# A change to a kernel

A Trainium2 kernel in raw Bass. Each change is traced through the code before it is run; then its result is given, and at the end why.

## The inputs

From the reference program:

~~~python
D_MODEL = 1024
BATCH = 1
SEQ = 2048
DEPTH = 1
DEC_BATCH = 8
DEC_SEQ = 16
PAST_LEN = 256
CHUNK = 64
LEFT_CHUNKS = 8
LEFT_CONTEXT = LEFT_CHUNKS * CHUNK
MIX_WIDTH = D_MODEL
HEAD_DIM = 64
ATT_WIDTH = MIX_WIDTH // 2
RWKV_WIDTH = MIX_WIDTH - ATT_WIDTH
ATT_HEADS = ATT_WIDTH // HEAD_DIM
RWKV_HEADS = RWKV_WIDTH // HEAD_DIM
MAX_REL_DIST = 128
DECAY_LORA = 64
ICLR_LORA = 64
RMS_EPS = 1e-6
GN_EPS = 64e-5
ATT_COLS = 4 * ATT_WIDTH
RWKV_SHIFT_COLS = 3 * RWKV_WIDTH + DECAY_LORA + ICLR_LORA
IN_COLS = ATT_COLS + RWKV_SHIFT_COLS + RWKV_WIDTH
kernel_name = 'hymba_chunkattn_rwkv7_stream_step'
F32 = jnp.float32
_drawn_inputs = setup_inputs
def setup_inputs(seed: int = 0) -> dict:
    key = jax.random.key(seed)
    ks = jax.random.split(key, 24)
    n = lambda i, shape: jax.random.normal(ks[i], shape, F32)
    win = min(LEFT_CONTEXT, PAST_LEN)
    return {
        'x_prompt': n(0, (BATCH, SEQ, D_MODEL)),
        'x_sample': n(1, (DEC_BATCH, DEC_SEQ, D_MODEL)),
        'cache_attn_k': n(2, (DEPTH, DEC_BATCH, ATT_HEADS, win, HEAD_DIM)),
        'cache_attn_v': n(3, (DEPTH, DEC_BATCH, ATT_HEADS, win, HEAD_DIM)),
        'state_rwkv_wkv': 0.1 * n(4, (DEPTH, DEC_BATCH, RWKV_HEADS, HEAD_DIM, HEAD_DIM)),
        'state_rwkv_shift': n(5, (DEPTH, DEC_BATCH, 1, RWKV_SHIFT_COLS)),
        'norm_gain': 1.0 + 0.05 * n(6, (DEPTH, D_MODEL)),
        'w_in': n(7, (DEPTH, D_MODEL, IN_COLS)) * D_MODEL ** -0.5,
        'q_norm_gain': 1.0 + 0.05 * n(8, (DEPTH, HEAD_DIM)),
        'k_norm_gain': 1.0 + 0.05 * n(9, (DEPTH, HEAD_DIM)),
        'rel_pos_bias': 0.1 * n(10, (DEPTH, ATT_HEADS, 2 * MAX_REL_DIST + 1)),
        'shift_mix': jax.random.uniform(ks[11], (DEPTH, RWKV_SHIFT_COLS), F32),
        'decay_base': jax.random.uniform(ks[12], (DEPTH, RWKV_WIDTH), F32, -6.0, -1.0),
        'decay_lora_up': 0.1 * n(13, (DEPTH, DECAY_LORA, RWKV_WIDTH)),
        'iclr_base': 0.1 * n(14, (DEPTH, RWKV_WIDTH)),
        'iclr_lora_up': n(15, (DEPTH, ICLR_LORA, RWKV_WIDTH)) * ICLR_LORA ** -0.5,
        'key_remove_scale': 0.85 + 0.05 * n(16, (DEPTH, RWKV_WIDTH)),
        'key_iclr_scale': 1.0 + 0.05 * n(17, (DEPTH, RWKV_WIDTH)),
        'bonus_scale': 0.1 * n(18, (DEPTH, RWKV_HEADS, HEAD_DIM)),
        'out_norm_gain': 1.0 + 0.05 * n(19, (DEPTH, RWKV_WIDTH)),
        'out_norm_bias': 0.01 * n(20, (DEPTH, RWKV_WIDTH)),
        'w_out': n(21, (DEPTH, MIX_WIDTH, D_MODEL)) * MIX_WIDTH ** -0.5,
    }
def setup_inputs(seed=0):
    import zlib
    import numpy as np
    out = dict(_drawn_inputs(seed))
    spreads = {}
    factors = {'q_norm_gain': 8.0, 'rel_pos_bias': 8.0, 'out_norm_gain': 3.085, 'out_norm_bias': 23.124}
    for name, (base, spread) in spreads.items():
        noise = np.random.default_rng([zlib.crc32(name.encode()), seed]).standard_normal(out[name].shape)
        drawn = base * np.exp(spread * noise) if base else spread * noise
        out[name] = __import__('jax').numpy.asarray(drawn.astype(out[name].dtype))
    for name, factor in factors.items():
        out[name] = (out[name] * factor).astype(out[name].dtype)
    return out
~~~

## The kernel

This version passes the check below. Parts that the changes do not touch are left out, as marked.

~~~python
import math
from contextlib import ExitStack
import concourse.bass as bass
from concourse import mybir
F32 = mybir.dt.float32
F32R = mybir.dt.float32r
ACT = mybir.ActivationFunctionType
ALU = mybir.AluOpType
AX_X = mybir.AxisListType.X
P = 128
D = 1024
KT = D // P
HD = 64
H = 8
PAIRS = H // 2
AW = H * HD
TILES = 16
DEC = TILES
NS, SL = 8, 16
# ... lines 20 to 25 left out
CH = 64
# ... lines 27 to 31 left out
def wait(eng, sem, value):
    if isinstance(value, int) and value <= 0:
        return
    eng.wait_ge(sem, value)
# ... lines 36 to 50 left out
AT_X, AT_W, AT_XT, AT_RAW, AT_TEMP = 0, 16384, 24576, 28672, 30720
AT_XS0, AT_CONSTS = AT_XT, AT_XT + SHIFT_COLS
AT_XS1, AT_PARAMS, AT_GATE_X = AT_W, AT_W + 2 * D, AT_W + 4 * D
AT_SPARE = AT_W + 4 * D - AW - P
SHIFT_W0, GT = 4, 4
SIZES = (4, 4, 3, 3, 3)
XS_BLOCKS, V_BLOCKS = (0, 1, 2, 3, 4, 5, 6, 7, 12), (8, 9, 10, 11)
XS_TILES = len(XS_BLOCKS)
# ... lines 59 to 62 left out
        at = 5 if g == 0 else 0
# ... lines 64 to 71 left out
class Shared:
    def __init__(self, nc, ctx):
        self.nc = nc
        self.base = (nc.sbuf_base + 31) // 32 * 32
        ctx.enter_context(nc.sbuf_tensor("slab", [P, SHARED_W], F32))
        def sem(name):
            return ctx.enter_context(nc.semaphore("n_" + name))
# ... lines 79 to 88 left out
        self.silu_ready, self.z_ready = sem("silu_ready"), sem("z_ready")
# ... lines 90 to 109 left out
def attention_phase(nc, io, shared):
    with ExitStack() as ctx:
        def sb(name, shape, dt=F32):
            return ctx.enter_context(nc.sbuf_tensor("a_" + name, shape, dt))
        held = []
        def sem(name):
            held.append(ctx.enter_context(nc.semaphore("a_" + name)))
            return held[-1]
        def bank(name, n=1):
            return ctx.enter_context(nc.psum_tensor("a_ps_" + name, [P, n * 512], F32))
# ... lines 120 to 124 left out
        def at(name, shape, word, dt=F32):
            return shared.place("a_" + name, shape, word, dt)
# ... lines 127 to 178 left out
        block = ctx.enter_context(nc.Block())
# ... lines 180 to 186 left out
        def _(sp):
# ... lines 188 to 206 left out
            def store_kv(t):
                rows = slice((t - 12) * P, (t - 11) * P)
# ... lines 209 to 541 left out
        def _(pe):
# ... lines 543 to 580 left out
            def scores(t, c):
# ... lines 582 to 589 left out
                def product(e, a, b, out):
                    half, r = slice(e * HD, (e + 1) * HD), ring(t, a)
# ... lines 592 to 670 left out
            weigh_values(TILES - 1, 2)
            turn_o(TILES - 2)
            turn_probs(TILES - 1, 3)
# ... lines 674 to 679 stand in the diff
    c = np.arange(P)[None, :]
    s = p % HD
    t = np.arange(HD)[None, :]
# ... lines 683 to 695 stand in the diff
PARAM_AT, PARAMS_W = {}, 0
for _name, _n in PARAMS:
    PARAM_AT[_name] = (PARAMS_W, _n)
# ... lines 699 to 704 left out
def rwkv_projection_phase(nc, io, shared):
    with ExitStack() as ctx:
        def sb(name, shape, dt=F32):
            return ctx.enter_context(nc.sbuf_tensor("j_" + name, shape, dt))
        held = []
        def sem(name):
            held.append(ctx.enter_context(nc.semaphore("j_" + name)))
            return held[-1]
        def at(name, shape, word, dt=F32):
            return shared.place("j_" + name, shape, word, dt)
# ... lines 715 to 736 left out
        ps = [ctx.enter_context(nc.psum_tensor(f"j_ps{i}", [P, GT * P], F32)) for i in range(2)]
# ... lines 738 to 747 left out
        block = ctx.enter_context(nc.Block())
# ... lines 749 to 780 left out
        def _(sp):
# ... lines 782 to 803 left out
            def store_v(t):
                sp.wait_ge(v_mixed, t + 1)
                for n in range(2):
                    tokens = slice(n * CH, (n + 1) * CH)
                    rows = v_raw[t % 2][tokens].rearrange("l (c g d) -> l c g d", g=2, d=HD)
                    for g in range(2):
                        sp.dma_start(io["v_tok"][t, g * CH:(g + 1) * CH, n * PAIRS * HD:(n + 1) * PAIRS * HD].rearrange("l (c d) -> l c d", d=HD),
                                     rows[:, :, g, :]).then_inc(v_stored, 16)
# ... lines 812 to 823 left out
            sp.dma_start(v_share[:], io["shift_v"][0:1, :].broadcast_to([P, AW])).then_inc(mix_loaded, 16)
# ... lines 825 to 1008 left out
        def _(pe):
            for g in range(GROUPS + 1):
                n = tiles_of(g)
                for q, m, c, a, j, i in units(g):
# ... lines 1013 to 1017 left out
                    if g == 0:
                        pe.wait_ge(w_lo_ready, 1 + W_ORDER.index(XS_BLOCKS[c] if c is not None else V_BLOCKS[-1]))
# ... lines 1020 to 1034 left out
    at = [next(r, None) for r in runs]
    while any(a is not None for a in at):
        i = min((a, i) for i, a in enumerate(at) if a is not None)[1]
        at[i] = next(runs[i], None)
def rwkv_phase(nc, io, shared):
    with ExitStack() as ctx:
        def sb(name, shape, dt=F32):
            return ctx.enter_context(nc.sbuf_tensor("r_" + name, shape, dt))
        held = []
        def sem(name):
            held.append(ctx.enter_context(nc.semaphore("r_" + name)))
            return held[-1]
# ... lines 1047 to 1051 left out
        PW = PAIRS * P
# ... lines 1053 to 1055 left out
        NCH = P // CH
        UNITS = NCH * PAIRS
        NB = NS // NCH
        def at(name, shape, word, dt=F32):
            return shared.place("r_" + name, shape, word, dt)
# ... lines 1061 to 1063 left out
        th = at("tanh", [HD, P], AT_SPARE + AW)
        TEMPS = ("sig", "acc", "inv_g", "a_gate", "kk", "kk_n", "fac", "kmod", "bmul", "rk", "bt", "kt", "w_mat")
        sig, acc, inv_g, a_gate, kk, kk_n, fac, kmod, bmul, rk, bt, kt, w_temp = (at(n, [P, PW], AT_TEMP + i * PW) for i, n in enumerate(TEMPS))
        kk_sq, first_kk_sq, first_run = sig, bt, kt
        kk_hi, kk_lo = at("kk_hi", [P, PW], AT_XS0 + XS_TILES * P, F32R), at("kk_lo", [P, PW], AT_XS1 + XS_TILES * P, F32R)
        head_sums = at("head_sums", [P, P], AT_XS1 + XS_TILES * P + PW, F32R)
        g_run = sb("g_run", [P, PAIRS, NS * (SL + 1)])
        late = sb("late", [P, 4 * NCH * PAIRS * 2 * CH])
        LATE = NCH * PAIRS * 2 * CH
        def second(i, part=0, parts=1):
            size = LATE // parts
            return late[:, i * LATE + part * size:i * LATE + (part + 1) * size]
        ar = [sb("ar", [P, PAIRS, NCH, 2, CH])[:], second(0).rearrange("p (c n k l) -> p c n k l", c=PAIRS, n=NCH, k=2)]
        g_last = sb2("g_last", [P, PAIRS, NS])
        v_tok, v_swap, k_swap, b_tok = (sb2(n, [P, UNITS, HD]) for n in ("v_tok", "v_swap", "k_swap", "b_tok"))
# ... lines 1079 to 1088 stand in the diff
        (w_hi, w_lo), (x_hi, x_lo), x_raw = shared.gate_w, shared.gate_x, shared.raw
        (out_hi, out_lo), z_gate, z_att, z = shared.out_w, shared.z_gate, shared.z_att, shared.z
        out_raw = x_raw + [at(f"out_raw{i}", [P, KT, P], AT_TEMP + (4 + i) * D) for i in range(2)]
        OUT_RAW = (0, 1, 0, 1, 2, 3, 0, 1)
        z_hi = [x_hi, at("z_hi1", [P, KT, P], AT_XS1, F32R)]
        z_lo = [x_lo, at("z_lo1", [P, KT, P], AT_XS1 + D, F32R)]
        gate_out = sb2("gate_out", [P, AW])
        y_tok, y_sq = sb("y_tok", [P, AW]), at("y_sq", [P, AW], AT_SPARE)
# ... lines 1097 to 1099 left out
        OF_AR = PAIRS * 2 * NB * CH
# ... lines 1101 to 1104 left out
        def bank(name):
            return ctx.enter_context(nc.psum_tensor("r_ps_" + name, [P, 512], F32))
        ps_job = [bank("job0"), bank("job1")]
        ps_level, ps_s = ctx.enter_context(nc.psum_tensor("r_ps_level", [P, NCH * 512], F32)), bank("s")
        ps_rhs, ps_y, ps_gate = bank("rhs"), bank("y"), bank("gate")
        def const(name, mode=None):
            at, n = CONST_AT[name if mode is None else f"{name}_{mode}"]
# ... lines 1112 to 1126 stand in the diff
        def bonus_scales(c):
            at = PARAM_AT["bonus_scale"][0] + c
            return params[:, at:at + 2]
        lora_w = param("lora")
        gn = param("out_norm").rearrange("p (j c d) -> p j c d", j=2, c=PAIRS)
        def spread(ap, n):
            return ap.rearrange("p (k o) -> p k o", o=1).broadcast_to([P, ap.shape[1], n])
        def repeated(ap, n):
            return ap.rearrange("p (o w) -> p o w", o=1).broadcast_to([P, n, ap.shape[1]])
        def c4(ap):
            return ap.rearrange("p (c n) -> p c n", c=PAIRS)
        def heads(ap):
            return ap.rearrange("p (h d) -> p h d", h=H)
        def pair_cols(c):
            return slice(c * P, (c + 1) * P)
        def half(i):
            return slice(i * HD, (i + 1) * HD)
        def unit(n, c):
            return n * PAIRS + c
        def cols(n, c):
            return slice(unit(n, c) * HD, (unit(n, c) + 1) * HD)
        def chunk(n):
            return slice(n * CH, (n + 1) * CH)
        def units_of(n):
            return slice(n * PAIRS, (n + 1) * PAIRS)
        def cols_of(n):
            return slice(n * PAIRS * HD, (n + 1) * PAIRS * HD)
# ... lines 1154 to 1156 left out
        gate_stored, w_hi_ready, w_lo_ready, x_hi_ready, x_lo_ready = sems2("gate_stored"), shared.gate_w_hi, shared.gate_w_lo, shared.gate_x_hi, shared.gate_x_lo
        set_up, run_ready, head_sums_ready = sem("set_up"), sem("run_ready"), sem("head_sums_ready")
        JOBS = ("decay", "iclr", "kk_sum", "k_tok", "b_tok", "B0", "B1", "K0", "K1", "bonus")
# ... lines 1160 to 1170 stand in the diff
        z_opened, z_gated, z_turned, z_hi_ready, z_lo_ready = sem("z_opened"), sem("z_gated"), sem("z_turned"), sem("z_hi_ready"), sem("z_lo_ready")
        y_summed, y_added = sem("y_summed"), sem("y_added")
        ar_masked, streams_read, v_masked, u_masked = sem("ar_masked"), sem("streams_read"), sem("v_masked"), sem("u_masked")
# ... lines 1174 to 1178 left out
        LEVELS = {"p": len(WIDTHS), "s": len(WIDTHS) - 2}
        LP = LEVELS["p"]
        LEVEL_AT, CHAIN_AT = 4.1, (20.5, 26.85)
        GRAM_AT = (25.05, 28.15)
        def place(name):
            for b, order in enumerate(JOB_ORDER):
                for i, (n, off) in enumerate(order):
                    if n == name:
                        return b, i, off
        def job_before(t, name):
            b, i, off = place(name)
# ... lines 1190 to 1210 left out
        def need(eng, t, *names):
            for n in names:
                eng.wait_ge(ready[n], t + 1)
# ... lines 1214 to 1270 left out
        block = ctx.enter_context(nc.Block())
        @block.sync
        def _(sp):
# ... lines 1274 to 1301 left out
            def load_go(n, gate_loaded, att_loaded):
                rows, b = slice(n * P, (n + 1) * P), n % 2
                sp.dma_start(z_gate[b][:].rearrange("p g n -> p (g n)"), io["gates"][rows, :]).then_inc(gate_loaded, 16)
                sp.dma_start(z_att[b][:, 0, :], io["o_att"][rows, :]).then_inc(att_loaded, 16)
# ... lines 1306 to 1383 left out
            def tail(t, u, mode):
                yield 24.8 if t < DEC - 2 else 20.5 if mode == "p" else 45.5 - LAST_TAIL
                need(sp, t, "out")
                for n in range(NCH):
                    rows = io["o_rwkv"][t * P + n * CH:t * P + (n + 1) * CH, :].rearrange("l (c g d) -> g l c d", g=2, d=HD)
# ... lines 1389 to 1406 left out
        def _(pool):
# ... lines 1408 to 1437 left out
                nc.gpsimd.tensor_tensor(c4(kmod[:]), xs[u][:, 4:8], c4(fac[:]), ALU.mult).then_inc(ready["kmod"], 1)
# ... lines 1439 to 1442 left out
                nc.gpsimd.tensor_tensor(c4(rk[:]), xs[u][:, 0:4], c4(kmod[:]), ALU.mult).then_inc(ready["rkr"], 1)
# ... lines 1444 to 1446 left out
                nc.gpsimd.tensor_tensor(bmul[:], kk_n[:], a_gate[:], ALU.mult).then_inc(ready["bmul"], 1)
# ... lines 1448 to 1451 left out
                nc.gpsimd.tensor_tensor(bm[u][:, :, 0, :], bm[u][:, :, 0, :], repeated(const("eye"), UNITS), ALU.add).then_inc(ready["a_eye"], 1)
            def back(t, u, mode):
                if mode == "s":
# ... lines 1455 to 1457 left out
                    for n in range(NCH):
                        yield (17, 28.2)[n]
                        pool.wait_ge(z_ready, LP * (t - 1) + LP)
# ... lines 1461 to 1463 left out
                        if n == 1:
                            yield 30
                            was_read(pool, t, "bonus")
                            nc.gpsimd.tensor_tensor(w_mat, v_tok[u][:], spread(bonus[u][:], HD), ALU.mult).then_inc(ready["v_bonus"], 1)
# ... lines 1468 to 1470 left out
                            nc.gpsimd.tensor_tensor(halves, halves, base, ALU.add).then_inc(ready["y_based"], 1)
# ... lines 1472 to 1474 left out
            def tail(t, u, mode):
# ... lines 1476 to 1494 left out
                nc.gpsimd.tensor_tensor(halves, halves, base, ALU.add).then_inc(ready["y_based"], 1)
                yield 18.3
                need(pool, t, "y_based", "v_bonus")
                nc.gpsimd.tensor_tensor(y_tok[:], y_tok[:], y_sq[:], ALU.add).then_inc(ready["out"], 1)
# ... lines 1499 to 1522 left out
        def _(act):
# ... lines 1524 to 1533 left out
            def mix(t, u, mode):
# ... lines 1535 to 1544 left out
                ps, read = written(act, t, "decay")
# ... lines 1546 to 1548 left out
                last.then_inc(read, 1)
                yield 18.2
                ps, read = written(act, t, "iclr")
# ... lines 1552 to 1554 left out
                last.then_inc(read, 1)
# ... lines 1556 to 1564 left out
                last.then_inc(ready["fac"], 1)
            def front(t, u, mode):
# ... lines 1567 to 1574 left out
                nc.scalar.activation(runs(g_run, mode)[:, :, :, 1:], by_run(c4(acc[:]), mode), ACT.Exp, scale=-KAPPA).then_inc(ready["g_run"], 1)
# ... lines 1576 to 1586 left out
                for name, buf in (("k_tok", k_swap), ("b_tok", b_tok)):
                    if name == "k_tok":
                        yield 14
                        ps, read = written(act, t, "bonus")
                        nc.scalar.activation(bonus[u][:], ps[:, 0:2 * UNITS].rearrange("p (m o) -> p m o", o=2)[:, :, 0], ACT.Copy).then_inc(read, 1)
                    yield {"k_tok": 22.9, "b_tok": 24.1}[name]
                    ps, read = written(act, t, name)
# ... lines 1594 to 1616 stand in the diff
                    nc.scalar.activation(rhs[:, units_of(n)].rearrange("p m d -> p (m d)"), ps_rhs[:, cols_of(n)], ACT.Copy).then_inc(rhs_ready, 1)
                    yield (23.7, 30)[n]
                    act.wait_ge(u_written, 2 * t + n + 1)
                    past(act, t, "ps_y")
                    nc.scalar.activation(u_tok[:, units_of(n)].rearrange("p m d -> p (m d)"), ps_u[:, cols_of(n)], ACT.Copy).then_inc(u_ready, 1)
# ... lines 1622 to 1631 left out
            def split_x(t):
                act.wait_ge(gate_x_loaded[t % 2], 16 * (t // 2 + 1))
                wait(act, x_hi_read, t)
                for i in range(2):
                    ks = slice(4 * i, 4 * i + 4)
                    nc.scalar.activation(x_hi[:, ks, :], x_raw[t % 2][:, ks, :], ACT.Copy).then_inc(x_hi_ready, 1)
            def copy_gates(t, j):
# ... lines 1639 to 1642 left out
                nc.scalar.activation(gate_out[j][:], ps_gate[:], ACT.Copy).then_inc(gate_copied, 1)
            def split_w(k):
# ... lines 1645 to 1650 left out
                nc.scalar.activation(out_hi[:, k, :], out_raw[b][:].rearrange("p k n -> p (k n)"), ACT.Copy).then_inc(shared.out_w_hi, 1)
            def open_gates(n, loaded, opened):
                act.wait_ge(loaded, 48 if loaded is go_loaded[n % 2] else 16)
# ... lines 1654 to 1672 left out
            def first_gates(t, u, mode):
# ... lines 1674 to 1676 left out
                for i in FIRST_SPLITS[t]:
# ... lines 1678 to 1680 left out
                    nc.scalar.activation(w_hi[:, j, ks, :], gate_block(x_raw[i % 2][:]), ACT.Copy).then_inc(w_hi_ready, 1)
# ... lines 1682 to 1685 left out
            def out(t, u, mode):
                def round_z(n, i):
                    act.wait_ge(z_turned, 2 * n + i + 1)
                    nc.scalar.activation(z_hi[n][:, 4 * i:4 * i + 4, :].rearrange("p k n -> p (k n)"), ps_job[i][:], ACT.Copy).then_inc(z_hi_ready, 1)
# ... lines 1690 to 1705 left out
                for i in range(2):
# ... lines 1707 to 1709 left out
                    nc.scalar.activation(x_hi[:, 4 * i:4 * i + 4, :].rearrange("p k n -> p (k n)"), ps_job[1][:], ACT.Copy).then_inc(shared.z_first_hi, 1)
# ... lines 1711 to 1715 left out
        @block.vector
        def _(dve):
            dve.wait_ge(set_up, 5)
            def bound_norm(t):
                ps, read = written(dve, t, "kk_sum")
                past(dve, t, "ahat", "bmul")
                nc.vector.tensor_scalar(kk_n[:], ps[:], 1e-24, None, ALU.max).then_inc(read, 1)
            def first_mix():
                yield 14.5
                need(dve, 0, "kk_hi", "kk_sq")
                nc.vector.tensor_tensor(kk_lo[:], first_kk_sq[:], kk_hi[:].bitcast(F32), ALU.subtract).then_inc(ready["kk_lo"], 1)
                yield 14.6
                dve.wait_ge(run_ready, 2)
                was_read(dve, 0, "decay")
                nc.vector.tensor_tensor_scan(acc[:], first_run[:], sig[:], 0.0, ALU.mult, ALU.add).then_inc(ready["acc"], 1)
                dve.wait_ge(shared.consts_loaded, 16)
                nc.vector.tensor_copy(head_sums[:], const("head_ones")).then_inc(head_sums_ready, 1)
                yield 32.45
                bound_norm(0)
            def mix(t, u, mode):
                if t == 0:
# ... lines 1737 to 1741 left out
                nc.vector.tensor_tensor_scan(acc[:], const("run", mode), sig[:], 0.0, ALU.mult, ALU.add).then_inc(ready["acc"], 1)
# ... lines 1743 to 1746 left out
            def scaled(u, kind, x, shifted, mode):
                g = runs(g_run, mode)
                size = CH if mode == "p" else SL
# ... lines 1750 to 1756 left out
            def front(t, u, mode):
# ... lines 1758 to 1770 left out
                scaled(u, 0, c4(kk_n[:]), True, mode).then_inc(ready["ahat"], 1)
                yield 10.4
                r_arrived(dve, t, u)
                scaled(u, 1, xs[u][:, 0:4], False, mode).then_inc(ready["rhat"], 1)
                yield 13.6
                need(dve, t, "bmul", "inv_g")
                was_written(dve, t, "B1")
                nc.vector.scalar_tensor_tensor(out=bt[:], in0=bmul[:], scalar=-1.0, in1=inv_g[:], op0=ALU.mult,
                                               op1=ALU.mult).then_inc(ready["bt"], 1)
                yield 17.7
                need(dve, t, "kmod")
                was_written(dve, t, "K1")
                nc.vector.tensor_tensor(kt[:], kmod[:], inv_g[:], ALU.mult).then_inc(ready["kt"], 1)
                yield 17.8
                wait(dve, state_ready, 2 * (t - 1))
                k = NCH if mode == "p" else NS
                nc.vector.tensor_copy(g_last[u][:, :, 0:k], runs(g_run, mode)[:, :, :, CH if mode == "p" else SL]).then_inc(ready["g_last"], 1)
                wait(dve, ready["ps_y"], t - 1)
# ... lines 1789 to 1804 stand in the diff
                                        ALU.mult).then_inc(state_ready, 1)
# ... lines 1806 to 1824 stand in the diff
                        dve.wait_ge(s_written, 2 * t + n + 1)
                        need(dve, t, "g_last")
                        nc.vector.tensor_tensor(state[:], state[:], ps_s[:, cols_of(n)].rearrange("p (c d) -> p c d", c=PAIRS),
                                                ALU.add).then_inc(s_added, 1)
                        if n == 0:
                            decay_state(t, u, n)
                else:
                    yield LEVEL_AT * 3
                    need(dve, t, "ahat", "rhat")
                    need(dve, t - 1, "ps_y")
                    stream_cols = const("stream_cols").rearrange("p (o b l) -> p o b l", o=1, b=NB).broadcast_to([P, 2, NB, CH])
                    for n in range(NCH):
# ... lines 1837 to 1856 left out
            def tail(t, u, mode):
# ... lines 1858 to 1860 left out
                nc.vector.tensor_reduce(y_sum, heads(ps_y[:]), AX_X, ALU.add).then_inc(ready["y_sum"], 1)
                need(dve, t, "y_sum")
                wait(dve, o_stored, 64 * t)
                nc.vector.scalar_tensor_tensor(out=heads(y_tok[:]), in0=spread(y_sum, HD), scalar=-1.0 / HD, in1=heads(ps_y[:]),
                                               op0=ALU.mult, op1=ALU.add).then_inc(ready["y_centred"], 1)
                halves = [ap.rearrange("p (n w) -> p n w", n=NCH) for ap in (rhs[:].rearrange("p m d -> p (m d)"), y_tok[:])]
                if mode == "s":
                    yield 2.2
                    need(dve, t, "y_centred")
                    dve.wait_ge(u_written, 2 * (DEC + 1))
# ... lines 1871 to 1874 left out
                nc.vector.tensor_reduce(y_var, heads(y_sq[:]), AX_X, ALU.add).then_inc(ready["y_var"], 1)
# ... lines 1876 to 1878 left out
                if mode == "s":
# ... lines 1880 to 1884 left out
                    nc.vector.tensor_tensor(y_tok[:], y_tok[:], w_temp[:], ALU.add).then_inc(ready["out"], 1)
# ... lines 1886 to 1905 left out
            def add_x(n, j):
                dve.wait_ge(y_summed, 2 * n + j + 1)
                dve.wait_ge(x_half_loaded[j], 16 * (n + 1))
                nc.vector.tensor_tensor(gate_out[j][:], gate_out[j][:], out_bank(j)[:], ALU.add).then_inc(y_added, 1)
# ... lines 1910 to 1946 left out
        def _(pe):
            all_units = [(n, c) for n in range(NCH) for c in range(PAIRS)]
            def turn_two(t, name, src, name_swap, src_swap):
                ps, done = free_bank(t, name)
# ... lines 1951 to 1960 left out
            def mix(t, u, mode):
# ... lines 1962 to 1974 left out
                pe.wait_ge(head_sums_ready, 1)
                need(pe, t, "kk_hi", "kk_lo")
                ps, done = free_bank(t, "kk_sum")
                nc.tensor.matmul(ps[:], head_sums[:], kk_hi[:], start=True, stop=False)
                nc.tensor.matmul(ps[:], head_sums[:], kk_lo[:], start=False, stop=True).then_inc(done, 1)
# ... lines 1980 to 1983 left out
            def front(t, u, mode):
# ... lines 1985 to 1987 left out
                ps, done = free_bank(t, "bonus")
# ... lines 1989 to 2014 left out
            def back(t, u, mode):
                L = LEVELS[mode]
                def from_key(n, c):
                    for g in range(2):
                        nc.tensor.matmul(ps_s[half(g), cols(n, c)], k_swap[u][half(1 - g), unit(n, c), :], v_swap[u][half(1 - g), unit(n, c), :],
# ... lines 2020 to 2026 left out
                for l in range(L):
                    yield LEVEL_AT * l
                    if l == 0:
                        if t == 0:
                            for c in range(PAIRS):
                                first_values(t, u, c)
                        need(pe, t, "a_eye", "z2", "y2", "z2_crossed")
                        wait(pe, u_ready, 2 * t)
# ... lines 2035 to 2040 stand in the diff
                        for n in range(NCH):
# ... lines 2042 to 2049 stand in the diff
                    wait(pe, z_ready, LP * t + l)
                    for c in range(PAIRS):
# ... lines 2052 to 2060 stand in the diff
                        if n == 0 and kind == 0:
                            from_key(0, c)
                        for g in range(2):
                            last = nc.tensor.matmul(out[half(g), cols(n, c)], ar[u][half(g), c, n, kind, :], state[half(g), c, :],
                                                    start=False, stop=last_one and c == PAIRS - 1)
                    return last
                def from_streams(n, kind, out, last_one):
                    for c in range(PAIRS):
                        for b in range(NB):
                            for g in range(2):
                                last = nc.tensor.matmul(out[half(g), cols(n, c)], ar_of[half(g), c, kind, b, :], states[half(g), c, n * NB + b, :],
                                                        start=False, stop=last_one and c == PAIRS - 1 and b == NB - 1)
                    return last
                def solve(n):
# ... lines 2075 to 2082 left out
                    last.then_inc(u_written, 1)
# ... lines 2084 to 2091 left out
                def to_streams(n):
# ... lines 2093 to 2099 left out
                    for tok, of, swap in ((k_swap, v_of, True), (b_tok, u_of, False)):
                        for c in range(PAIRS):
                            ps, at = (ps_s[:], ps_streams)[c // 2], slice((c % 2) * NB * HD, (c % 2 + 1) * NB * HD)
# ... lines 2103 to 2112 left out
                for n in range(NCH):
# ... lines 2114 to 2131 left out
                    pe.wait_ge(z_ready, LP * t + L)
# ... lines 2133 to 2149 left out
            def gate_products(t, j, first, n):
                for i in range(first, first + n):
# ... lines 2152 to 2162 left out
                    if j == 1 and i == 2 * KT - 1:
                        mm.then_inc(x_hi_read, 1)
# ... lines 2165 to 2226 left out
def output_phase(nc, io, shared):
    with ExitStack() as ctx:
        def sb(name, shape, dt=F32):
            return ctx.enter_context(nc.sbuf_tensor("o_" + name, shape, dt))
        def sem(name):
            return ctx.enter_context(nc.semaphore("o_" + name))
# ... lines 2233 to 2238 left out
        def at(name, shape, word, dt=F32):
            return shared.place("o_" + name, shape, word, dt)
# ... lines 2241 to 2256 left out
        ps_s = ctx.enter_context(nc.psum_tensor("o_ps_s", [P, 512], F32))
        ps_o = ctx.enter_context(nc.psum_tensor("o_ps_o", [P, 512], F32))
        ident_zero, ident_ready = sem("ident_zero"), sem("ident_ready")
        w_lo_ready, g_loaded, o_loaded, gate_ready, z_ready = shared.out_w_lo, shared.g_loaded, shared.o_loaded, shared.silu_ready, shared.z_ready
        x_loaded, y_stored = ([sem(f"{n}{i}") for i in range(2)] for n in ("x_loaded", "y_stored"))
        z_turned, z_hi_ready, z_lo_ready = sem("z_turned"), sem("z_hi_ready"), sem("z_lo_ready")
        y_summed, y_ready = sem("y_summed"), sem("y_ready")
# ... lines 2264 to 2271 left out
        block = ctx.enter_context(nc.Block())
# ... lines 2273 to 2277 left out
        def _(sp):
            def load_go(n):
                wait(sp, z_ready, n - 1)
                rows = slice((n + TILE0) * P, (n + TILE0 + 1) * P)
# ... lines 2282 to 2300 left out
            def store_o(b):
                sp.wait_ge(o_ready, b + 1)
                rows = io["o_att"][DEC * P + b * SL:DEC * P + (b + 1) * SL, :]
# ... lines 2304 to 2377 left out
        def _(dve):
# ... lines 2379 to 2387 left out
            def add(t, j):
# ... lines 2389 to 2394 left out
            def place_queries():
                dve.wait_ge(new_loaded, 16 * 6)
                dve.wait_ge(q_zero, 1)
                for i in range(2):
                    half = slice(i * HD, (i + 1) * HD)
# ... lines 2400 to 2521 left out
def laid_out(inputs):
# ... lines 2523 to 2549 left out
    rows = [inputs["norm_gain"][0].reshape(KT, P).T]
    rows += [np.tile(inputs[n][0], 2)[:, None] for n in ("q_norm_gain", "k_norm_gain")]
# ... lines 2552 to 2590 left out
~~~

## The check

Each version is built for the chip and then run in the instruction-level simulator with its race detector on. The run must end, and the outputs must be finite and agree with the reference within bounds. A version can fail by a data race, a semaphore race, a deadlock, NaN or inf, wrong values, a read of memory that it has not written, or a refusal by the build. The simulator fills memory that was never written with NaN and refuses most reads of bytes that still belong to an earlier tile. The race detector takes semaphore waits and drains, with what follows from them, as order. Queue order serves between TensorE's matmuls and transposes, except in the row-tile case below; on another engine it does not order a compute instruction's write after an earlier compute instruction's read, whatever the distance. It also counts as data races, when nothing orders them, two engines on one PSUM bank and 32-partition quadrant, reads included; two matmuls from different row tiles of one tiling mode into one bank and quadrant; and two Pool instructions in which different Q7 cores both read or both write the same 16 partitions, the cores being counted from each operand's start partition. A wait on an engine's compute instruction covers its earlier compute instructions. Most reads of SBUF or PSUM bytes last written under another tensor's name are refused, padding included.

## Change 1, to the kernel above

~~~diff
--- before.py
+++ after.py
@@ -674,6 +674,7 @@
             weigh_values(TILES - 1, 3)
             turn_o(TILES - 1)
 WIDTHS = (4, 8, 16, 32, 64)
+BLK = 32
 def shape_constants():
     import numpy as np
     p = np.arange(P)[:, None]
@@ -683,13 +684,16 @@
     out = {"ident": p == c, "head_ones": p // HD == c // HD, "head_of": p // HD == np.arange(2)[None, :],
            "stream_of": s // SL == np.arange(NS // 2)[None, :],
            "stream_cols": np.broadcast_to((np.arange(NS // 2)[:, None] == t // SL).reshape(1, -1), (P, NS // 2 * HD)),
-           "eye": s == t, "pairs": (s // 2 == t // 2) & (s <= t)}
+           "eye": s == t, "pairs": ((s % BLK // 2 == t // 2) & (s % BLK <= t))[:, 0:BLK], "upper": s < BLK, "lower": s >= BLK,
+           "block": s // BLK == t // BLK}
     for mode, size in (("p", CH), ("s", SL)):
         same = s // size == t // size
         out[f"gram_{mode}"] = np.concatenate([same & (s < t), same & (s <= t)], 1)
+        if mode == "p":
+            out["near_p"] = np.concatenate([same & (s < t) & (s // BLK == t // BLK), same & (s <= t)], 1)
         out[f"run_{mode}"] = np.broadcast_to(np.arange(PAIRS * P)[None, :] % size != 0, (P, PAIRS * P))
     out["levels"] = np.concatenate([(s // w == t // w) & (s % w >= w // 2) & (t % w < w // 2) | (s == t)
-                                    for w in WIDTHS], 1)
+                                    for w in WIDTHS[:-1]], 1)
     return {k: np.ascontiguousarray(v, np.float32) for k, v in out.items()}
 PARAMS = [(name, PAIRS) for name in ("decay_base", "iclr_base", "key_remove_scale", "key_iclr_scale", "bonus_scale")]
 PARAMS += [("lora", AW), ("out_norm", 2 * AW // 2)]
@@ -1079,10 +1083,15 @@
         km, bm = ([sb(n, [P, UNITS, 2, CH])[:], second(i).rearrange("p (m k l) -> p m k l", m=UNITS, k=2)]
                   for i, n in ((1, "km"), (2, "bm")))
         bonus = sb2("bonus", [P, UNITS])
-        z_mat, y_mat = ([sb(n, [P, UNITS, CH])[:], second(3, i, 2).rearrange("p (m l) -> p m l", m=UNITS)]
-                        for i, n in enumerate(("z_mat", "y_mat")))
+        z_mat, yz = ([sb(n, [P, UNITS, CH])[:], second(3, i, 2).rearrange("p (m l) -> p m l", m=UNITS)]
+                     for i, n in enumerate(("z_mat", "yz")))
+        y_blk, z_blk = ([x.rearrange("p m l -> p (m l)")[:, i * UNITS * BLK:(i + 1) * UNITS * BLK].rearrange("p (m l) -> p m l", m=UNITS) for x in yz]
+                        for i in range(2))
+        z_cross = [at(f"z_cross{i}", [P, PAIRS, BLK], AT_SPARE - (2 - i) * PAIRS * BLK)[:] for i in range(2)]
         w_mat = w_temp[:].rearrange("p (m l) -> p m l", m=UNITS)
-        z_cross, y_cross = at("z_cross", [P, PAIRS, CH], AT_XS1 + XS_TILES * P + PW + P)[:], at("y_cross", [P, PAIRS, CH], AT_SPARE - PAIRS * CH)[:]
+        w_low = w_temp[:]
+        off_at = AT_XS1 + XS_TILES * P + PW + P - BLK
+        off = at("off", [P, (1 + UNITS) * BLK], off_at)
         rhs, u_tok = sb("rhs", [P, UNITS, HD]), sb("u_tok", [P, UNITS, HD])
         state = sb("state", [P, PAIRS, HD])
         states = at("states", [P, PAIRS, NS, HD], AT_GATE_X + 2 * D)
@@ -1112,15 +1121,16 @@
             return consts[:, at:at + n]
         ident = const("ident")
         level_banks = ps_level[:].rearrange("p (n k w) -> p n k w", n=NCH, k=2)
-        ps_w, ps_q = level_banks[:, :, 0, :], level_banks[:, :, 1, :]
+        ps_w, ps_z = level_banks[:, :, 0, 0:PAIRS * BLK], level_banks[:, :, 1, 0:PAIRS * BLK]
         ps_u, ps_streams = ps_level[:, 0:512], ps_level[:, 512:1024]
         CROSSED = 1
-        def crossed_z(t):
-            return y_mat[1][:, 0:PAIRS, :] if t == DEC else z_cross
         def side(n, g):
             return 1 - g if n == CROSSED else g
-        def level_cols(n, c):
-            return slice(n * 512 + c * CH, n * 512 + (c + 1) * CH)
+        def level_cols(n, k, c):
+            at = n * 512 + k * 256 + c * BLK
+            return slice(at, at + BLK)
+        def by_units(ap):
+            return ap.rearrange("p n (m l) -> p n m l", m=PAIRS)
         def param(name):
             at, n = PARAM_AT[name]
             return params[:, at:at + n]
@@ -1160,11 +1170,11 @@
         job_written, job_read = ({n: sem(f"{n}_{what}") for n in JOBS} for what in ("written", "read"))
         ready = {n: sem(n + "_ready") for n in (
             "tanh", "acc", "g_run", "inv_g", "g_last", "kk", "kk_sq", "kk_hi", "kk_lo", "kk_log", "rnorm", "kk_n",
-            "ahat", "rhat", "fac", "kmod", "bmul", "bt", "kt", "rkr", "a_eye", "z2", "y2", "z2_crossed",
+            "ahat", "rhat", "fac", "kmod", "bmul", "bt", "kt", "rkr", "a_eye", "z1", "z2", "y2", "z2_crossed", "z_spread",
             "y_sum", "y_centred", "y_sq", "y_var", "y_log", "y_rstd", "y_scaled", "y_gained", "y_based",
             "v_bonus", "out", "ps_y")}
         w_written, w_ready, q_written, z_ready, y_ready = sem("w_written"), sem("w_ready"), sem("q_written"), sem("z_ready"), sem("y_ready")
-        y_crossed, x_hi_read = sem("y_crossed"), sem("x_hi_read")
+        x_hi_read = sem("x_hi_read")
         rhs_written, rhs_ready, u_written, u_ready = sem("rhs_written"), sem("rhs_ready"), sem("u_written"), sem("u_ready")
         s_written, s_added, state_ready, o_stored = sem("s_written"), sem("s_added"), sem("state_ready"), shared.o_stored
         go_loaded, x_half_loaded, y_stored = sems2("go_loaded"), sems2("x_half_loaded"), shared.y_stored
@@ -1594,23 +1604,29 @@
                     nc.scalar.activation(buf[u][:].rearrange("p m d -> p (m d)"), ps[:], ACT.Copy).then_inc(read, 1)
                 yield 31.3
                 need(act, t, "z2")
+                wait(act, q_written, LP * (t - 1))
                 for g in range(2):
-                    last = nc.scalar.activation(crossed_z(t)[half(1 - g)], z_mat[u][half(g), units_of(CROSSED), :], ACT.Copy)
+                    last = nc.scalar.activation(z_cross[u][half(1 - g)], z_blk[u][half(g), units_of(CROSSED), :], ACT.Copy)
                 last.then_inc(ready["z2_crossed"], 1)
             def back(t, u, mode):
                 for l in range(LEVELS[mode] - 1):
                     yield LEVEL_AT * l + 3.2
                     act.wait_ge(q_written, LP * t + l + 1)
-                    wait(act, z_ready, LP * t + l)
-                    nc.scalar.activation(y_mat[u][:].rearrange("p (n m) l -> p n (m l)", n=NCH), ps_q, ACT.Copy).then_inc(y_ready, 1)
-                    act.wait_ge(y_ready, (LP - 1) * t + l + 1)
                     for g in range(2):
-                        last = nc.scalar.activation(y_cross[half(1 - g)], y_mat[u][half(g), units_of(CROSSED), :], ACT.Copy)
-                    last.then_inc(y_crossed, 1)
-                l = LEVELS[mode] - 1
-                yield LEVEL_AT * l + 3.2
-                act.wait_ge(q_written, LP * t + l + 1)
-                nc.scalar.activation(z_mat[u][:].rearrange("p (n m) l -> p n (m l)", n=NCH), ps_q, ACT.Copy).then_inc(z_ready, 1)
+                        nc.scalar.activation(z_cross[u][half(1 - g)], by_units(ps_z)[half(g), CROSSED], ACT.Copy)
+                    if l < len(WIDTHS) - 2:
+                        nc.scalar.activation(z_blk[u][:, units_of(0)], by_units(ps_z)[:, 0], ACT.Copy).then_inc(z_ready, 1)
+                    else:
+                        nc.scalar.activation(z_blk[u].rearrange("p (n m) l -> p n (m l)", n=NCH), ps_z, ACT.Copy).then_inc(z_ready, 1)
+                if mode == "p":
+                    l = LEVELS[mode] - 1
+                    yield LEVEL_AT * l + 3.2
+                    act.wait_ge(q_written, LP * t + l + 1)
+                    need(act, t, "z_spread")
+                    for g in range(2):
+                        rows = slice(g * HD, g * HD + BLK)
+                        last = nc.scalar.activation(z_mat[u][rows, :, BLK:].rearrange("p (n m) l -> p n m l", n=NCH), by_units(ps_z)[rows], ACT.Copy)
+                    last.then_inc(z_ready, 1)
                 for n in range(NCH):
                     yield CHAIN_AT[n] + 0.7
                     act.wait_ge(rhs_written, 2 * t + n + 1)
@@ -1789,16 +1805,25 @@
                 for name, out, n in (("B0", bm, 0), ("K0", km, 0), ("B1", bm, 1), ("K1", km, 1)):
                     yield GRAM_AT[n] + 1.2
                     ps, read = written(dve, t, name)
-                    nc.vector.tensor_tensor(out[u][:, units_of(n)].rearrange("p c k l -> p c (k l)"), c4(ps[:]),
-                                            repeated(const("gram", mode), PAIRS), ALU.mult).then_inc(read, 1)
+                    split = mode == "p" and out is bm
+                    last = nc.vector.tensor_tensor(out[u][:, units_of(n)].rearrange("p c k l -> p c (k l)"), c4(ps[:]),
+                                                   repeated(const("near" if split else "gram", mode), PAIRS), ALU.mult)
+                    if split:
+                        wait(dve, w_written, LP * t)
+                        dve.wait_ge(head_sums_ready, 1)
+                        last = nc.vector.tensor_scalar(off[:, (1 + n * PAIRS) * BLK:(1 + (n + 1) * PAIRS) * BLK].rearrange("p (c l) -> p c l", c=PAIRS),
+                                                       c4(ps[:])[:, :, BLK:CH], const("upper"), None, ALU.mult)
+                    last.then_inc(read, 1)
                     if name == "K1":
                         yield 31.2
                         need(dve, t, "a_eye")
-                        wait(dve, u_written, 2 * (t - 1))
-                        nc.vector.tensor_tensor(z_mat[u][:], bm[u][:, :, 0, :], repeated(const("pairs"), UNITS), ALU.mult).then_inc(ready["z2"], 1)
+                        wait(dve, q_written, LP * (t - 1))
+                        nc.vector.tensor_tensor(z_blk[u], bm[u][:, :, 0, 0:BLK], bm[u][:, :, 0, BLK:CH], ALU.add).then_inc(ready["z1"], 1)
+                        need(dve, t, "z1")
+                        nc.vector.tensor_tensor(z_blk[u], z_blk[u], repeated(const("pairs"), UNITS), ALU.mult).then_inc(ready["z2"], 1)
                         yield 31.4
                         need(dve, t, "z2")
-                        nc.vector.transpose(y_mat[u][:].rearrange("p m n -> p (m n)"), z_mat[u][:].rearrange("p m n -> p (m n)")).then_inc(ready["y2"], 1)
+                        nc.vector.transpose(y_blk[u].rearrange("p m n -> p (m n)"), z_blk[u].rearrange("p m n -> p (m n)")).then_inc(ready["y2"], 1)
             def decay_state(t, u, n):
                 dve.wait_ge(s_added, 2 * t + n + 1)
                 nc.vector.tensor_tensor(state[:], state[:], g_last[u][:, :, n:n + 1].broadcast_to([P, PAIRS, HD]),
@@ -1806,19 +1831,39 @@
             def back(t, u, mode):
                 L = LEVELS[mode]
                 for l in range(L):
-                    level = repeated(const("levels")[:, l * CH:(l + 1) * CH], UNITS)
                     yield LEVEL_AT * l + 1.2
                     dve.wait_ge(w_written, LP * t + l + 1)
-                    nc.vector.tensor_tensor(w_mat.rearrange("p (n m) l -> p n m l", n=NCH), ps_w.rearrange("p n (m l) -> p n m l", m=PAIRS),
-                                            level.rearrange("p (n m) l -> p n m l", n=NCH), ALU.mult).then_inc(w_ready, 1)
+                    if l < len(WIDTHS) - 1:
+                        level = const("levels")[:, l * CH:(l + 1) * CH].rearrange("p (a k l) -> p a k l", a=1, k=2).broadcast_to([P, PAIRS, 2, BLK])
+                        for n in range(NCH):
+                            spread_w = ps_w[:, n].rearrange("p (m o l) -> p m o l", m=PAIRS, o=1).broadcast_to([P, PAIRS, 2, BLK])
+                            last = nc.vector.tensor_tensor(w_mat[:, units_of(n)].rearrange("p m (k l) -> p m k l", k=2), spread_w, level, ALU.mult)
+                        last.then_inc(w_ready, 1)
+                    else:
+                        nc.vector.tensor_scalar(w_low[:, 0:UNITS * BLK].rearrange("p (n w) -> p n w", n=NCH), ps_w, const("lower"), None,
+                                                ALU.mult).then_inc(w_ready, 1)
                     if l < L - 1:
+                        yield LEVEL_AT * l + 3.3
+                        dve.wait_ge(q_written, LP * t + l + 1)
+                        for n in range(NCH):
+                            last = nc.vector.transpose(y_blk[u][:, units_of(n)].rearrange("p m l -> p (m l)"), ps_z[:, n])
+                        last.then_inc(y_ready, 1)
+                    if l == len(WIDTHS) - 2:
                         yield LEVEL_AT * l + 4
-                        dve.wait_ge(y_ready, (LP - 1) * t + l + 1)
-                        nc.vector.transpose(z_mat[u][:, units_of(1 - CROSSED), :].rearrange("p m l -> p (m l)"),
-                                            y_mat[u][:, units_of(1 - CROSSED), :].rearrange("p m l -> p (m l)"))
-                        dve.wait_ge(y_crossed, (LP - 1) * t + l + 1)
-                        nc.vector.transpose(crossed_z(t).rearrange("p m l -> p (m l)"),
-                                            y_cross.rearrange("p m l -> p (m l)")).then_inc(z_ready, 1)
+                        dve.wait_ge(z_ready, LP * t + l + 1)
+                        wait(dve, u_written, 2 * (t - 1))
+                        spread_z = z_blk[u].rearrange("p m (o l) -> p m o l", o=1).broadcast_to([P, UNITS, 2, BLK])
+                        block = const("block").rearrange("p (a k l) -> p a k l", a=1, k=2).broadcast_to([P, UNITS, 2, BLK])
+                        nc.vector.tensor_tensor(z_mat[u].rearrange("p m (k l) -> p m k l", k=2), spread_z, block, ALU.mult).then_inc(ready["z_spread"], 1)
+                if mode == "s":
+                    yield LEVEL_AT * (L - 1) + 3.3
+                    dve.wait_ge(q_written, LP * t + L)
+                    wait(dve, u_written, 2 * (t - 1))
+                    block = const("block").rearrange("p (a k l) -> p a k l", a=1, k=2).broadcast_to([P, PAIRS, 2, BLK])
+                    for n in range(NCH):
+                        spread_z = ps_z[:, n].rearrange("p (m o l) -> p m o l", m=PAIRS, o=1).broadcast_to([P, PAIRS, 2, BLK])
+                        last = nc.vector.tensor_tensor(z_mat[u][:, units_of(n)].rearrange("p m (k l) -> p m k l", k=2), spread_z, block, ALU.mult)
+                    last.then_inc(z_ready, 1)
                 if mode == "p":
                     for n in range(NCH):
                         yield (25.3, 31.7)[n]
@@ -2035,6 +2080,7 @@
                         was_read(pe, t, "K1")
                     else:
                         pe.wait_ge(y_ready, (LP - 1) * t + l)
+                        pe.wait_ge(z_ready, LP * t + l)
                     if t == DEC and l == L - 1:
                         wait(pe, ready["y_centred"], t)
                     for c in range(PAIRS):
@@ -2042,8 +2088,9 @@
                             if t == DEC and l == L - 1:
                                 value(t, u, 1, c // 2, 2 * (c % 2) + n, ps_y)
                             for g in range(2):
-                                last = nc.tensor.matmul(ps_level[half(side(n, g)), level_cols(n, c)], bm[u][half(g), unit(n, c), 0, :],
-                                                        y_mat[u][half(g), unit(n, c), :], start=True, stop=True)
+                                k = unit(n, c)
+                                a = bm[u][half(g), k, 0, :] if l < len(WIDTHS) - 1 else off[half(g), k * BLK:(k + 2) * BLK]
+                                last = nc.tensor.matmul(ps_level[half(side(n, g)), level_cols(n, 0, c)], a, y_blk[u][half(g), k, :], start=True, stop=True)
                     last.then_inc(w_written, 1)
                     yield LEVEL_AT * l + 2.1
                     pe.wait_ge(w_ready, LP * t + l + 1)
@@ -2052,9 +2099,10 @@
                         for n in range(NCH):
                             for g in range(2):
                                 at = half(side(n, g))
-                                z, w = crossed_z(t)[at, c, :] if n == CROSSED else z_mat[u][at, unit(n, c), :], w_mat[at, unit(n, c), :]
-                                q_cols = level_cols(n, PAIRS + c)
-                                last = nc.tensor.matmul(ps_level[half(g), q_cols], z if l < L - 1 else w, w if l < L - 1 else z, start=True, stop=True)
+                                k = unit(n, c)
+                                w = w_mat[at, k, :] if l < len(WIDTHS) - 1 else w_low[at, k * BLK:(k + 2) * BLK]
+                                z = z_cross[u][at, c, :] if n == CROSSED else z_blk[u][at, k, :]
+                                last = nc.tensor.matmul(ps_level[half(g), level_cols(n, 1, c)], w, z, start=True, stop=True)
                     last.then_inc(q_written, 1)
                 def from_state(n, kind, out, last_one):
                     for c in range(PAIRS):
~~~

### Trace

1. Diff, in order.
   - Constants: `BLK = 32`; "pairs" is cut to 32 columns; "upper", "lower", "block" and "near_p" are new; "levels" keeps four widths.
   - Buffers: `y_mat` gives way to `yz`, split into `y_blk` and `z_blk`. `z_cross` becomes two tensors under AT_SPARE. `off` is placed at the end of `head_sums` less 32 words. `w_low` is a flat view of `w_temp`.
   - PSUM views: `ps_w` and `ps_z` are the first 128 columns of each 256-column half of the two `ps_level` banks.
   - Semaphores: `y_crossed` goes; ready["z1"] and ready["z_spread"] arrive.
   - ACT: front copies `z_cross`; back copies `ps_z` into `z_cross` and `z_blk`, then the last level into `z_mat`.
   - DVE front: near masks, `off`, z1, z2 and y2. DVE back: level masks, transposes out of `ps_z`, spreads into `z_mat`.
   - PE: an extra `z_ready` wait, 32-column products, and `off`/`w_low` at the last level.

2. Space and offsets. `off` is 9·32 = 288 words starting 32 before the end of `head_sums`, so it ends 256 words past it, exactly where the old `z_cross` (4·64 = 256) ended. The new `z_cross` pair takes AT_SPARE−256 to AT_SPARE, the old `y_cross` range. The footprint is unchanged.

3. Level shapes. For l < 4, `bm[...,0,:]` is K=64 by M=64 and `y_blk` is K=64 by N=32, so the output is 64 partitions by 32 columns. `level_cols(n, 0, c)` runs from n·512 + c·32, and k=1 adds 256. The highest end is 512+256+128 = 896, inside bank 1. The views `ps_w` and `ps_z` match. The last-level `w_low[:, k*BLK:(k+2)*BLK]` for k=7 reads words 224 to 287. Words 256 to 287 were left by level 3's `w_mat` write in the same `w_temp`; they feed only output rows 32 to 63 of each half, and ACT reads rows `g*HD` to `g*HD + BLK`. Finite and unused.

4. Semaphore counts, mode p. `y_ready` rises for l = 0..3, four per t, matching `(LP - 1) * t + l`. `z_ready` rises for l = 0..3 and once at the last level, five per t. Mode s has L = 3: ACT raises `z_ready` for l = 0 and 1, DVE raises the third after `q_written >= LP*t + 3`, matching `LP * t + L`. That q product follows PE's wait on the earlier `z_ready` value, so the two incrementing engines are ordered. The counts balance, and no cycle appears: ACT and DVE each need only `q_written`, while the next PE level needs both.

5. Does the new ACT `z_cross` copy overwrite data that PE still reads? ACT waits `q_written >= LP*t + l + 1`, so the level's q matmuls are complete, and the next ones wait `z_ready`. In front, `wait(act, q_written, LP * (t - 1))` covers the earlier same-parity tile. The same value guards `z_blk` on DVE. Closed.

6. Who reads `ps_z` after each q product? The old block had one reader: ACT copied `ps_q` to `y_mat`, and DVE transposed from SBUF after `y_ready` or `y_crossed`. Those waits went with the removed lines. Now there are two.
   - ACT: `act.wait_ge(q_written, LP * t + l + 1)`, then copies from `by_units(ps_z)[half(g), CROSSED]` (bank 1) for g = 0 and 1, then `by_units(ps_z)[:, 0]` (bank 0), ending in `z_ready`.
   - DVE: `dve.wait_ge(q_written, LP * t + l + 1)`, then `nc.vector.transpose(y_blk..., ps_z[:, n])` for n = 0 (bank 0) and n = 1 (bank 1), ending in `y_ready`.

7. Is there an order between these? Take t = 0, l = 0. PE raises `q_written` to 1. ACT passes and reads bank 1, partitions 0 to 63 and 64 to 127, then bank 0. DVE passes on the same value and reads bank 0, then bank 1, on all 128 partitions. Between its wait and its transposes DVE has no `z_ready` wait; at l = 0 its last one belongs to no earlier event of this level. ACT has no `y_ready` wait in the printed loop. The `yield` figures 3.2 and 3.3 place code in each engine's own stream and make no cross-engine wait. The first common join is PE at l = 1, after both reads.

8. Does reading alone matter? Both are reads of one PSUM bank and quadrant by two engines. The Trainium skill's page on PSUM says ScalarE and VectorE reads of one bank × quadrant raise PSUM_COLLISION, reads against reads included, even at disjoint columns, and can return wrong data. The check counts it as a data race. The same pair recurs at l = 1 and 2 and again at l = 3, where ACT reads the whole of `ps_z`; the `z_ready` wait at l = 3 comes after DVE's transposes. In mode s it recurs for l = 0 and 1.

9. The last-level operand `off`. DVE writes blocks 1 to 8: `off[:, (1 + n * PAIRS) * BLK:...]`. PE reads `off[half(g), k * BLK:(k + 2) * BLK]`, and for k = 0 that starts at block 0, which no line writes under that name. Its bytes are the last 32 columns of `head_sums`, holding 0 or 1 from `const("head_ones")`; `dve.wait_ge(head_sums_ready, 1)` orders the bytes. The values are finite and masked by "lower", but the bytes were last written under another tensor's name, which the check refuses. How `shared.place` records names is in lines left out. This read comes at l = 4 of t = 0, after four levels that already hold the clash of step 7.

10. The algebra, briefly. "near_p" drops the cross block of the strict part, so `bm` becomes block diagonal and levels 4 to 32 work on 32-wide blocks folded by the z1 addition. `off` keeps the upper-right block, and the last q product lands in `z_mat[rows, :, BLK:]` after `z_spread`. That is a block inverse with its off-diagonal term; no arithmetic fault shows in the printed lines. The DVE write of `z_mat` waits `u_written` of t−2, and ACT waits `z_spread` before its partial write.

11. Weighing. ACT and DVE reading the two `ps_level` banks after the same `q_written` value, with no wait between them, is unordered on every schedule and is met at the first level of the first tile. The padded read of `off` under a foreign name is a second fault, met at the last level of that tile. The forecast is a PSUM bank conflict reported as a data race.

Verdict before the run: it fails with a data race (chance of passing: 5 in 100).

### Result

The version failed with a data race.

~~~text
PsumBankConflict: PSUM bank conflict (core 0): Activation READ(r_ps_level) and the earlier DVE READ(r_ps_level) both use PSUM bank 3, partitions 0-31, and nothing orders them: the earlier instruction is DVE instruction #442 and engine Activation is only synchronized with DVE instructions through #439.
Prior Instruction I-12057 : DVE StreamTranspose out=[dt.float32@r_yz_set+128:[[512, 128], [1, 128]]] in=[dt.float32@r_ps_level_set+768:[[1024, 128], [1, 128]]]  update:S[r_y_ready]++1
Current Instruction I-10391 : ACT Activation wait:S[r_q_written]>=1 out=[dt.float32@r_z_cross0_9074_set+8192:[[128, 64], [1, 128]]] in=[dt.float32@r_ps_level_set+768:[[1024, 64], [1, 128]], 0, 1, 0] func=ActivationFunctionType.Copy 
~~~

## Trying a fix

Step 7 found it. Activation waits `q_written` >= 1 and reads `r_ps_level` from word 768; DVE #442, a StreamTranspose raising `r_y_ready`, reads the same words. Activation knows DVE only through #439. A DVE wait on `z_ready` supplies the order. Step 9's foreign padding in `off` is mended too.

~~~diff
--- before.py
+++ after.py
@@ -1091,6 +1091,7 @@
         w_mat = w_temp[:].rearrange("p (m l) -> p m l", m=UNITS)
         w_low = w_temp[:]
-        off_at = AT_XS1 + XS_TILES * P + PW + P - BLK
-        off = at("off", [P, (1 + UNITS) * BLK], off_at)
+        off_at = AT_XS1 + XS_TILES * P + PW + P
+        off = at("off", [P, UNITS * BLK], off_at)
+        off_first = at("off_first", [P, 2 * BLK], AT_SPARE - 2 * PAIRS * BLK - 2 * BLK)
         rhs, u_tok = sb("rhs", [P, UNITS, HD]), sb("u_tok", [P, UNITS, HD])
         state = sb("state", [P, PAIRS, HD])
@@ -1812,5 +1813,7 @@
                         wait(dve, w_written, LP * t)
                         dve.wait_ge(head_sums_ready, 1)
-                        last = nc.vector.tensor_scalar(off[:, (1 + n * PAIRS) * BLK:(1 + (n + 1) * PAIRS) * BLK].rearrange("p (c l) -> p c l", c=PAIRS),
+                        if n == 0:
+                            nc.vector.tensor_scalar(off_first[:], ps[:, 0:CH], const("upper"), None, ALU.mult)
+                        last = nc.vector.tensor_scalar(off[:, n * PAIRS * BLK:(n + 1) * PAIRS * BLK].rearrange("p (c l) -> p c l", c=PAIRS),
                                                        c4(ps[:])[:, :, BLK:CH], const("upper"), None, ALU.mult)
                     last.then_inc(read, 1)
@@ -1846,4 +1849,5 @@
                         yield LEVEL_AT * l + 3.3
                         dve.wait_ge(q_written, LP * t + l + 1)
+                        dve.wait_ge(z_ready, LP * t + l + 1)
                         for n in range(NCH):
                             last = nc.vector.transpose(y_blk[u][:, units_of(n)].rearrange("p m l -> p (m l)"), ps_z[:, n])
@@ -2090,5 +2094,7 @@
                             for g in range(2):
                                 k = unit(n, c)
-                                a = bm[u][half(g), k, 0, :] if l < len(WIDTHS) - 1 else off[half(g), k * BLK:(k + 2) * BLK]
+                                a = off_first[half(g), :] if k == 0 else off[half(g), (k - 1) * BLK:(k + 1) * BLK]
+                                if l < len(WIDTHS) - 1:
+                                    a = bm[u][half(g), k, 0, :]
                                 last = nc.tensor.matmul(ps_level[half(side(n, g)), level_cols(n, 0, c)], a, y_blk[u][half(g), k, :], start=True, stop=True)
                     last.then_inc(w_written, 1)
~~~

DVE now reads only after the last Activation copy of the level, and PE already joins both before the next write; counts stay the same. Unit 0 gets its own 64 words, 19520 to 19583, above the parameters' end at 19476, with both blocks written under one name. The main risks are an unseen tenant of those words and a later fault in the chain or the sample tile that the early clash hid. Chance of passing: 72 in 100.

The patched version passed the check.

The pass confirms that the program is free of the reported race under the check with both hunks in place; it was not run on a chip. The patch cures the fault by real order. It gives up the overlap in which ACT and DVE read different banks of `ps_level` at one level. No run tested the `off_first` hunk alone, so the need for it is not proven. The forecast's free words rest on left-out placements.

## Why change 1 failed

The rule comes from the message and the check: two engines that read one PSUM bank and quadrant need an order between them, and a shared wait on the producer gives none. The kernel before the change had one reader of the q product, ACT, and the DVE transposes took their data from SBUF.

A chip would likely be harmed: the Trainium skill's page on PSUM states that ScalarE and VectorE reads of one bank and quadrant at once raise PSUM_COLLISION and can return wrong data.

The trace in hindsight. The forecast was right. Steps 6 to 8 decided it: two readers released by one `q_written` value, with no wait between them, at the tile and level that the message shows.

Step 4 is false in "ACT and DVE each need only `q_written`": at l = 3 DVE also has `dve.wait_ge(z_ready, LP * t + l + 1)`, and at the last level ACT has `need(act, t, "z_spread")`. These join without a cycle, so its conclusion stands.

Step 2's "The footprint is unchanged" holds for the buffers it lists but not for the constants: "near_p", "block", "upper" and "lower" add 194 columns while "pairs" and "levels" lose 96, so they grow by 98. The failure did not turn on this.

Step 9's second fault was never reached. The patched version removes it: unit 0 reads `off_first`, whose two blocks are both written from the same product, and `off` now starts at the end of `head_sums`. How `shared.place` records names is left out, and no run had the new wait with the old `off`, so whether the check would have refused that read is open.

To carry over. When a change lets two engines access one PSUM bank and quadrant, reads included, check that waits or drains, directly or through another engine, order the two accesses, because a shared wait on the producer does not.
